# A change to a kernel

A Trainium2 kernel in Tile. Each change is traced through the code before it is run; then its result is given, and at the end why.

## The inputs

From the reference program:

~~~python
D_MODEL = 2048
BATCH = 1
SEQ = 256
DEPTH = 2
HEAD_DIM = 64
HALF_DIM = HEAD_DIM // 2
N_MIXERS = 4
N_HEADS_PER_MIXER = 8
MIX_WIDTH = N_MIXERS * N_HEADS_PER_MIXER * HEAD_DIM
IN_COLS = 4 * MIX_WIDTH + N_HEADS_PER_MIXER
N_QK_NORMED = 3
ROPE_THETA = 10000.0
RMS_EPS = 1e-6
Q_BLOCK = 128
DILATED_SEGMENTS = ((128, 1), (512, 4), (2048, 16))
MOBA_BLOCK = 256
MOBA_TOPK = 3
MOBA_Q_CHUNK = 64
NEG = -1e30
SCALE = HEAD_DIM ** -0.5
kernel_name = "hybrid_parallel_heads_dilated_stickbreak_moba_fox"
_drawn_inputs = setup_inputs
def setup_inputs(seed: int = 0) -> dict:
    key = jax.random.key(seed)
    ks = jax.random.split(key, 7)
    x = jax.random.normal(ks[0], (BATCH, SEQ, D_MODEL), jnp.float32)
    norm_gain = 1.0 + 0.02 * jax.random.normal(ks[1], (DEPTH, D_MODEL), jnp.float32)
    w_in = jax.random.normal(ks[2], (DEPTH, D_MODEL, IN_COLS), jnp.float32) * D_MODEL ** -0.5
    q_norm_gain = 1.0 + 0.02 * jax.random.normal(ks[3], (DEPTH, N_QK_NORMED, HEAD_DIM), jnp.float32)
    k_norm_gain = 1.0 + 0.02 * jax.random.normal(ks[4], (DEPTH, N_QK_NORMED, HEAD_DIM), jnp.float32)
    forget_bias = jax.random.uniform(ks[5], (DEPTH, N_HEADS_PER_MIXER), jnp.float32, 1.0, 5.0)
    w_out = jax.random.normal(ks[6], (DEPTH, MIX_WIDTH, D_MODEL), jnp.float32) * MIX_WIDTH ** -0.5
    return {"x": x, "norm_gain": norm_gain, "w_in": w_in, "q_norm_gain": q_norm_gain,
            "k_norm_gain": k_norm_gain, "forget_bias": forget_bias, "w_out": w_out}
def setup_inputs(seed=0):
    import zlib
    import numpy as np
    out = dict(_drawn_inputs(seed))
    spreads = {}
    factors = {'norm_gain': 5.144, 'q_norm_gain': 8.0, 'k_norm_gain': 8.0}
    for name, (base, spread) in spreads.items():
        noise = np.random.default_rng([zlib.crc32(name.encode()), seed]).standard_normal(out[name].shape)
        drawn = base * np.exp(spread * noise) if base else spread * noise
        out[name] = __import__('jax').numpy.asarray(drawn.astype(out[name].dtype))
    for name, factor in factors.items():
        out[name] = (out[name] * factor).astype(out[name].dtype)
    return out
~~~

## The kernel

This version passes the check below. Lines that stand in the diff are not repeated here, as marked.

~~~python
import math
from contextlib import ExitStack
import numpy as np
import concourse.bass as bass
import concourse.tile as tile
from concourse import mybir
from concourse._compat import with_exitstack
from concourse.masks import make_identity
F32 = mybir.dt.float32
F32R = mybir.dt.float32r
AF = mybir.ActivationFunctionType
OP = mybir.AluOpType
AX = mybir.AxisListType
P = 128
D_MODEL = 2048
SEQ = 256
DEPTH = 2
HD = 64
NH = 8
MIXW = 2048
KT = D_MODEL // P
CW = 512
NT = SEQ // P
EPS = 1e-6
SCALE = HD ** -0.5
NEG = -1e30
AUG = HD + 2
A, B, C, D = range(4)
IN_ORDER = [
    ("q", A), ("k", A), ("v", A),
    ("q", C), ("k", C), ("v", C),
    ("g", A), ("q", D), ("k", D), ("v", D),
    ("g", C), ("q", B), ("k", B), ("v", B),
    ("g", D), ("g", B),
]
# ... lines 36 to 42 stand in the diff
        for s in range(4):
            units += [(c, s, 0), (c, s, 1)]
    o = len(IN_ORDER)
    for c in (0, 1):
        for s in range(3):
            units += [(o + c, s, 0), (o + c, s, 1)]
    for c in (0, 1):
        units += [(o + c, 3, 0), (o + c, 3, 1)]
    for c in (2, 3):
# ... lines 52 to 77 stand in the diff
    ROWS = [(UNITS[2 * i][0], UNITS[2 * i][1], UNITS[2 * i][2]) for i in range(NU // 2)]
    raw, wh, wl = {}, {}, {}
    def load_raw(i):
        if i >= len(ROWS):
            return
        l, c, s = ROWS[i]
        t = raw_p.tile([P, 4, CW], F32, tag="raw", name=f"raw{i}")
        if i == 0:
            for h in range(4):
                nc.sync.dma_start(t[:, h, :], w_all[l, c, s, :, h, :])
                if h == 1:
                    load_xt(0)
        else:
            nc.sync.dma_start(t, w_all[l, c, s])
        raw[i] = t
    def split(u):
        if u >= NU:
# ... lines 95 to 102 stand in the diff
                V.tensor_sub(b[:, j, :], r[:, j, :], a[:, j, :])
        else:
            S.activation(a, r[:, 2 * h:2 * h + 2, :], AF.Copy)
            V.tensor_sub(b, r[:, 2 * h:2 * h + 2, :], a)
        wh[u], wl[u] = a, b
        if h == 1:
            raw.pop(u // 2)
    ident = const.tile([P, P], F32, name="ident")
    ones = const.tile([P, SEQ], F32, name="ones")
    rope_sb = const.tile([P, 2, NT, HD], F32, name="rope_sb")
    mask_sb = const.tile([P, N_MASK], F32, name="mask_sb")
    gain_sb = const.tile([P, DEPTH, KT], F32, name="gain_sb")
    wf_sb = const.tile([P, DEPTH, KT, NH], F32, name="wf_sb")
    fb_sb = const.tile([NH, DEPTH], F32, name="fb_sb")
    x_sb = big.tile([P, NT, D_MODEL], F32, name="x_sb")
    xh = big.tile([P, KT, SEQ], F32R, name="xh")
    xl = big.tile([P, KT, SEQ], F32R, name="xl")
    yh = big.tile([P, KT, SEQ], F32R, name="yh")
    yl = big.tile([P, KT, SEQ], F32R, name="yl")
# ... lines 122 to 136 stand in the diff
        S.activation(a, v, AF.Ln)
        S.activation(y, a, AF.Exp, scale=-0.5)
        V.scalar_tensor_tensor(a, y, -0.5, v, op0=OP.mult, op1=OP.mult)
        V.tensor_mul(a, a, y)
# ... lines 141 to 159 stand in the diff
        V.tensor_scalar(v, ssq, 1.0 / D_MODEL, EPS, op0=OP.mult, op1=OP.add)
        y = rsqrt_of(v, NT, f"r{l}")
# ... lines 162 to 191 stand in the diff
        gk = lay.tile([P, 3, 2, 2, HD], F32, tag="qkg", name=f"qkg{l}", bufs=1)
        nc.sync.dma_start(gk, qk_gain[l])
        tb = lay.tile([P, 2, 2, 2, NT, HD], F32, tag="tabs", name=f"tabs{l}", bufs=1)
        for n in range(2):
            for j in range(2):
                for a in range(2):
                    g = gk[:, n, j, a, :].unsqueeze(1).to_broadcast([P, NT, HD])
                    G.tensor_mul(tb[:, n, j, a], rope_sb[:, a], g)
        tabs[l] = (gk, tb)
    st = {}
    def get(l, m):
        return st.setdefault((l, m), {})
# ... lines 204 to 222 stand in the diff
        V.tensor_mul(v, ss, r2)
        V.tensor_scalar(v, v, 1.0 / HD, EPS, op0=OP.mult, op1=OP.add)
# ... lines 225 to 382 stand in the diff
            for i in range(2):
                for t, (a, b) in enumerate(((0, 128), (128, 384))):
                    mk = dil_m[:, a:b] if m == A else cau_m[:, 256 - (b - a):256]
# ... lines 386 to 465 stand in the diff
        l, c, s, h = UNITS[u]
        a, b = wh.pop(u), wl.pop(u)
# ... lines 468 to 476 stand in the diff
                k = 4 * OUT_MIX[s] + 2 * h + j
                hi, lo = yh, yl
# ... lines 479 to 484 stand in the diff
                    w = slice(cb * P, (cb + 1) * P)
                    T.matmul(o, lhsT=a[:, j, w], rhs=hi[:, k, :], start=first and cb % 2 == 0, stop=False,
                             skip_group_check=True)
                    T.matmul(o, lhsT=a[:, j, w], rhs=lo[:, k, :], start=False, stop=False, skip_group_check=True)
                    T.matmul(o, lhsT=b[:, j, w], rhs=hi[:, k, :], start=False, stop=last and cb % 2 == 1,
                             skip_group_check=True)
            else:
                for t in range(NT):
                    ts = slice(t * P, (t + 1) * P)
# ... lines 494 to 512 stand in the diff
    for s in range(1, 3):
        load_xt(s)
    load_raw(1)
    for s in range(3, 5):
        load_xt(s)
    make_identity(nc, ident)
    G.memset(ones, 1.0)
# ... lines 520 to 528 stand in the diff
    for u in range(NU):
        l, c, s, h = UNITS[u]
        lu = u % len(LU)
        if u % 2 == 0:
            load_raw(u // 2 + LA_RAW)
        if u == 0:
            for t in range(NT):
                nc.sync.dma_start(x_sb[:, t, :], x_tok[t])
            nc.sync.dma_start(rope_sb, rope)
            nc.sync.dma_start(wf_sb, wf)
            nc.sync.dma_start(fb_sb, f_bias)
            nc.sync.dma_start(mask_sb, masks)
        if u + LA_SPLIT < NU:
            split(u + LA_SPLIT)
        if u < 6:
            k = 2 * (u + 2)
            if u + 5 < 8:
# ... lines 546 to 561 stand in the diff
    cos, sin = np.cos(ang).astype(np.float32), np.sin(ang).astype(np.float32)
    both = np.stack([np.concatenate([cos, cos], 1), np.concatenate([-sin, sin], 1)])
    return np.ascontiguousarray(both.reshape(2, NT, P, HD).transpose(2, 0, 1, 3))
def _masks():
    p = np.arange(P)
    rows = []
    def blocks(f):
        q0 = f(p[:, None], np.arange(P)[None, :])
        q1 = f(P + p[:, None], np.arange(SEQ)[None, :])
        return np.concatenate([q0, q1], 1)
    def dilated(q, k):
        d = q - k
        n = sum(((d >= 0) & (d % dil == 0) & (d // dil <= w // dil)).astype(np.float64)
                for w, dil in ((128, 1), (512, 4), (2048, 16)))
        return np.where(n > 0, np.log(np.maximum(n, 1.0)) / SCALE, NEG)
# ... lines 577 to 582 stand in the diff
        np.asarray(t) for t in (x, norm_gain, w_in, q_norm_gain, k_norm_gain, forget_bias, w_out))
    x2 = x.reshape(SEQ, D_MODEL)
    nin = len(IN_ORDER)
    w_all = np.empty((DEPTH, nin + 4, 4, P, 4, CW), np.float32)
    for l in range(DEPTH):
        for c, (kind, m) in enumerate(IN_ORDER):
            col = KIND[kind] * MIXW + m * NH * HD
            w_all[l, c] = w_in[l, :, col:col + CW].reshape(4, 4, P, CW).transpose(0, 2, 1, 3)
        for c in range(4):
            w = w_out[l, :, c * CW:(c + 1) * CW].reshape(4, 4, P, CW).transpose(0, 2, 1, 3)
            w_all[l, nin + c] = w[OUT_MIX]
    g = np.stack([q_norm_gain, k_norm_gain], 2)
    g = np.stack([g, np.concatenate([g[..., HD // 2:], g[..., :HD // 2]], -1)], 3)
    return {
        "x_tok": np.ascontiguousarray(x2.reshape(NT, P, D_MODEL)),
        "x_tr": np.ascontiguousarray(x2.T.reshape(KT, P, SEQ).transpose(1, 0, 2)),
        "w_all": w_all,
        "wf": np.ascontiguousarray(w_in[:, :, 4 * MIXW:].reshape(DEPTH, KT, P, NH).transpose(2, 0, 1, 3)),
        "gain": np.ascontiguousarray(norm_gain.reshape(DEPTH, KT, P).transpose(2, 0, 1)),
        "qk_gain": np.ascontiguousarray(np.broadcast_to(g[:, None], (DEPTH, P, 3, 2, 2, HD))),
        "f_bias": np.ascontiguousarray(forget_bias.T),
        "rope": _rope_tables(),
        "masks": _masks(),
    }
def kernel(**inputs):
    import concourse.bacc as _bacc
    from concourse.bass_utils import run_bass_kernel_spmd as _run
    nc = _bacc.Bacc("TRN2", target_bir_lowering=False, num_devices=1, dynamic_dma_scratch_size=1024)
    arrays, args = {}, []
    for name, a in _layout(**inputs).items():
        arrays[f"in_{name}_dram"] = a
        args.append(nc.dram_tensor(f"in_{name}_dram", a.shape, mybir.dt.from_np(a.dtype), kind="ExternalInput").ap())
    args.append(nc.dram_tensor("out_0_dram", (NT, P, D_MODEL), F32, kind="ExternalOutput").ap())
    with tile.TileContext(nc) as tc:
        hybrid_kernel(tc, *args)
    r = _run(nc, [arrays], core_ids=[0])
    return r.results[0]["out_0_dram"].reshape(1, SEQ, D_MODEL)
~~~

## The check

Each version is built for the chip and then run in the instruction-level simulator with its race detector on. The run must end, and the outputs must be finite and agree with the reference within bounds. A version can fail by a data race, a semaphore race, a deadlock, NaN or inf, wrong values, a read of memory that it has not written, or a refusal by the build. The simulator fills memory that was never written with NaN and refuses most reads of bytes that still belong to an earlier tile. Tile gives a tile its slot at its first write; tiles of one tag take their slots in the order in which the code first writes them, while other ready work may be reordered; a deadlock over slots is found when the kernel is built.

## Change 1, to the kernel above

~~~diff
--- before.py
+++ after.py
@@ -36,7 +36,7 @@
 KIND = {"q": 0, "k": 1, "v": 2, "g": 3}
 OUT_MIX = [A, C, D, B]
 NORM_IDX = {A: 0, C: 1, D: 2}
-N_MASK = 384 + 256 + 384
+N_MASK = 384 + 256 + 384 + NH
 def units_of_layer():
     units = []
     for c in range(len(IN_ORDER)):
@@ -52,26 +52,87 @@
         for s in range(4):
             units += [(o + c, s, 0), (o + c, s, 1)]
     return units
+class Plan:
+    def __init__(self):
+        self.clock = {}
+        self.ready = {}
+        self.last = {}
+    def now(self):
+        return self.clock.get("T", 0.0)
+    def run(self, eng, cost, outs, ins):
+        start = self.clock.get(eng, 0.0)
+        for t in ins:
+            r, e = self.ready.get(t, (0.0, eng))
+            start = max(start, r + (0.0 if e == eng else 0.06))
+        for t in outs:
+            start = max(start, self.last.get(t, 0.0))
+        end = start + cost
+        self.clock[eng] = end
+        for t in outs:
+            self.ready[t] = (end, eng)
+        for t in (*outs, *ins):
+            self.last[t] = max(self.last.get(t, 0.0), end)
+def _tile_of(a):
+    t = getattr(a, "tensor", None)
+    return None if t is None else t.name
+class Engine:
+    def __init__(self, plan, eng, name):
+        self.plan, self.eng, self.name = plan, eng, name
+    def __getattr__(self, op):
+        f = getattr(self.eng, op)
+        def call(*args, **kw):
+            r = f(*args, **kw)
+            aps = [a for a in (*args, *kw.values()) if _tile_of(a)]
+            outs = [kw[k] for k in ("out", "accum_out") if k in kw]
+            if "out" not in kw and args and _tile_of(args[0]):
+                outs.insert(0, args[0])
+            if not outs:
+                return r
+            names = {_tile_of(o) for o in outs}
+            ins = {_tile_of(a) for a in aps} - names
+            if any(a is not o and _tile_of(a) in names for a in aps for o in outs):
+                ins |= names
+            self.plan.run(self.name, self.cost(op, outs[0], aps, args, kw), names, ins)
+            return r
+        return call
+    def cost(self, op, out, aps, args, kw):
+        n = out.free_size()
+        if self.name == "T":
+            four = aps[-1].dtype == F32
+            if op == "transpose":
+                return 0.109
+            if "lhsT" in kw and kw["lhsT"].shape[-1] <= HD:
+                four = four / 2
+            return max(n, 256) * 0.000425 if not four else n * 0.00169 * four
+        if self.name == "S":
+            return 0.19 + n * 0.00087
+        if self.name == "G":
+            return 0.15 + n * 0.0023
+        if op == "tensor_tensor_reduce":
+            return 0.2 + n * 0.00104
+        if op == "tensor_tensor_scan":
+            return 0.2 + n * 0.00104
+        if op == "reduce_sum":
+            return 0.2 + max(a.free_size() for a in aps) * 0.00104
+        return 0.2 + n * (0.00052 if op in ("tensor_scalar_mul", "tensor_scalar") else 0.00104)
 @with_exitstack
 def hybrid_kernel(ctx, tc, x_tok, x_tr, w_all, wf, gain, qk_gain, f_bias, rope, masks, out):
     nc = tc.nc
-    V, S, G, T = nc.vector, nc.scalar, nc.gpsimd, nc.tensor
+    plan = Plan()
+    V, S, G, T = (Engine(plan, e, n) for e, n in ((nc.vector, "V"), (nc.scalar, "S"), (nc.gpsimd, "G"), (nc.tensor, "T")))
     const = ctx.enter_context(tc.tile_pool(name="const", bufs=1))
     raw_p = ctx.enter_context(tc.tile_pool(name="raw", bufs=3))
-    wh_p = ctx.enter_context(tc.tile_pool(name="whp", bufs=3))
-    wl_p = ctx.enter_context(tc.tile_pool(name="wlp", bufs=3))
     big = ctx.enter_context(tc.tile_pool(name="big", bufs=1))
     lay = ctx.enter_context(tc.tile_pool(name="lay", bufs=1))
-    qk_p = ctx.enter_context(tc.tile_pool(name="qkp", bufs=2))
-    v_p = ctx.enter_context(tc.tile_pool(name="vp", bufs=2))
-    tmp_p = ctx.enter_context(tc.tile_pool(name="tmp", bufs=5))
-    qkt_p = ctx.enter_context(tc.tile_pool(name="qktp", bufs=2))
-    pr_p = ctx.enter_context(tc.tile_pool(name="prp", bufs=2))
-    o_p = ctx.enter_context(tc.tile_pool(name="op", bufs=2))
+    work = ctx.enter_context(tc.tile_pool(name="work", bufs=1))
     sm_p = ctx.enter_context(tc.tile_pool(name="sm", bufs=4))
+    ATT, WB = 4, 3
     proj = ctx.enter_context(tc.tile_pool(name="proj", bufs=4, space=bass.MemoryType.PSUM))
-    att = ctx.enter_context(tc.tile_pool(name="att", bufs=4, space=bass.MemoryType.PSUM))
+    att = ctx.enter_context(tc.tile_pool(name="att", bufs=ATT, space=bass.MemoryType.PSUM))
     ctx.enter_context(tc.manual_schedule())
+    rings = {t: (work, n, []) for t, n in dict(q=2, k=2, v=2, tmp=5, gs=4, qkt0=2, qkt1=2, p=2, be=1, pt=2, o=2, wh=WB, wl=WB).items()}
+    rings["att"] = (att, ATT, [])
+    rings["proj"] = (proj, 4, [])
     LU = units_of_layer()
     UNITS = [(l, *u) for l in range(DEPTH) for u in LU]
     NU = len(UNITS)
@@ -95,8 +156,8 @@
             return
         h = u % 2
         r = raw[u // 2]
-        a = wh_p.tile([P, 2, CW], F32R, tag="wh", name=f"wh{u}")
-        b = wl_p.tile([P, 2, CW], F32R, tag="wl", name=f"wl{u}")
+        a = new("wh", (P, 2, CW), f"wh{u}", F32R)
+        b = new("wl", (P, 2, CW), f"wl{u}", F32R)
         if u == 0:
             for j in range(2):
                 S.activation(a[:, j, :], r[:, j, :], AF.Copy)
@@ -122,15 +183,18 @@
     dil_m = mask_sb[:, 0:384]
     cau_m = mask_sb[:, 384:640]
     str_m = mask_sb[:, 640:1024]
+    sel = mask_sb[:, 1024:1024 + NH]
     xt_in = {}
+    flags = set()
     def load_xt(s):
-        t = tmp_p.tile([P, 2, SEQ], F32, tag="tmp", name=f"xt{s}")
+        t = new("tmp", (P, 2, SEQ), f"xt{s}")
         nc.sync.dma_start(t, x_tr[:, 2 * s:2 * s + 2, :])
         xt_in[s] = t
     def split_x(src, kt, l):
         g = gain_sb[:, l, kt:kt + 1]
         S.activation(xh[:, kt, :], src, AF.Copy, scale=g)
         V.scalar_tensor_tensor(xl[:, kt, :], src, g, xh[:, kt, :], op0=OP.mult, op1=OP.subtract)
+        flags.add((l, "x", kt))
     def rsqrt_of(v, n, name):
         y = sm_p.tile([P, n], F32, tag=f"rsq_y{n}", name=f"{name}_y")
         a = sm_p.tile([P, n], F32, tag=f"rsq_a{n}", name=f"{name}_a")
@@ -141,19 +205,62 @@
         V.scalar_tensor_tensor(y, a, 1.5, y, op0=OP.add, op1=OP.mult)
         return y
     tasks = []
-    flags = set()
-    def spawn(g):
-        tasks.append([g, 0])
+    PAIRS = 3
+    res = {"pairs": 0}
+    TOL = 0.3
+    BEHIND = (2.5, 4.0)
+    behind = [0.0]
+    def spawn(g, first=False):
+        at = sum(t[2] for t in tasks) if first else len(tasks)
+        tasks.insert(at, [g, None, first])
     def run_tasks():
+        moved = False
         for t in list(tasks):
-            if t[1] > 0:
-                t[1] -= 1
+            behind[0] = BEHIND[t[2]]
+            if t[1] is not None and not t[1]():
                 continue
+            moved = True
             try:
-                w = next(t[0])
-                t[1] = (w or 1) - 1
+                t[1] = next(t[0])
             except StopIteration:
                 tasks.remove(t)
+        return moved
+    def advance():
+        if not run_tasks():
+            plan.clock["T"] = plan.now() + 0.2
+            assert plan.now() < 5000, [(t[0].__name__, t[0].gi_frame.f_lineno, t[0].gi_frame.f_locals.get("nm")) for t in tasks]
+    def coming(names, tol):
+        return all(plan.ready.get(n, (0.0, ""))[0] <= plan.now() + tol for n in names)
+    def pe(*aps, **need):
+        names = [_tile_of(a) for a in aps]
+        return lambda: coming(names, 0.0) and room(0.0, **need)
+    def vs(*aps, **need):
+        names = [_tile_of(a) for a in aps]
+        return lambda: (coming(names, TOL) and room(TOL, **need)
+                        and all(plan.clock.get(e, 0.0) <= plan.now() + behind[0] for e in "VS"))
+    def new(tag, shape, name, dtype=F32):
+        pool, bufs, live = rings[tag]
+        assert len(live) < bufs or live[-bufs][1], (tag, name)
+        t = pool.tile(list(shape), dtype, tag=tag, name=name, bufs=bufs)
+        if len(live) >= bufs:
+            plan.last[_tile_of(t)] = plan.last.get(live[-bufs][0], 0.0)
+        live.append([_tile_of(t), False])
+        owner[_tile_of(t)] = live[-1]
+        return t
+    def done(*ts):
+        for t in ts:
+            owner[_tile_of(t)][1] = True
+    def room(tol, **need):
+        for tag, n in need.items():
+            _, bufs, live = rings[tag]
+            for i in range(n):
+                j = len(live) + i - bufs
+                if j >= 0 and not (live[j][1] and plan.last.get(live[j][0], 0.0) <= plan.now() + tol):
+                    return False
+        return True
+    owner = {}
+    def bank(name, shape=(P, CW)):
+        return new("att", shape, name)
     rr = {}
     def token_scale(l, ssq):
         v = sm_p.tile([P, NT], F32, tag="rv", name=f"rv{l}")
@@ -162,30 +269,31 @@
         r = lay.tile([P, 2, NT], F32, tag="r", name=f"r{l}", bufs=2)
         V.tensor_copy(r[:, 0, :], y)
         V.tensor_mul(r[:, 1, :], y, y)
-        dg = tmp_p.tile([P, NT, P], F32, tag="tmp", name=f"dg{l}")
+        dg = new("tmp", (P, NT, P), f"dg{l}")
         for t in range(NT):
             V.tensor_scalar_mul(dg[:, t, :], ident, r[:, 0, t:t + 1])
         rr[l] = [r, None, dg]
     def token_rows(l):
         dg = rr[l][2]
-        ps = att.tile([P, CW], F32, tag="att", name=f"rb_ps{l}")
+        ps = bank(f"rb_ps{l}")
         for t in range(NT):
             T.matmul(ps[:, t * P:(t + 1) * P], lhsT=ones[:, 0:P], rhs=dg[:, t, :], start=True, stop=True)
         rb = lay.tile([P, SEQ], F32, tag="rb", name=f"rb{l}", bufs=2)
         S.activation(rb, ps[:, 0:SEQ], AF.Copy)
+        done(ps, dg)
         rr[l][1] = rb
     def first_scale():
         ss = sm_p.tile([P, NT], F32, tag="ssx", name="ssx0")
         sp = sm_p.tile([P, NT, 4], F32, tag="ssp", name="ssp0", bufs=2)
         for c in range(4):
             for t in range(NT):
-                sq = tmp_p.tile([P, CW], F32, tag="tmp", name=f"sq0_{c}{t}")
+                sq = new("tmp", (P, CW), f"sq0_{c}{t}")
                 S.activation(sq, x_sb[:, t, c * CW:(c + 1) * CW], AF.Square, accum_out=sp[:, t, c:c + 1])
-            if c % 2:
-                yield
+                done(sq)
+            yield vs(sp, tmp=2)
         V.reduce_sum(ss, sp, axis=AX.X)
         token_scale(0, ss)
-        yield
+        yield pe(rr[0][2], att=1)
         token_rows(0)
     tabs = {}
     def rope_tables(l):
@@ -204,19 +312,24 @@
     def evac_qk(l, m, j, ps):
         s = get(l, m)
         nm = f"{'qk'[j]}{l}{m}"
+        yield lambda: l in rr
+        yield vs(rr[l][0], *ps, **{"qk"[j]: 1})
         r, rb, _ = rr[l]
         if m == B:
-            x = qk_p.tile([P, NT, CW], F32, tag="qk"[j], name=nm)
+            x = new("qk"[j], (P, NT, CW), nm)
             for t in range(NT):
                 S.activation(x[:, t, :], ps[t], AF.Copy, scale=r[:, 0, t:t + 1])
+            done(*ps)
             s["qk"[j]] = x
             return
         ss = sm_p.tile([P, NT, NH], F32, tag="ss", name=f"ss{nm}")
         for t in range(NT):
-            sq = tmp_p.tile([P, CW], F32, tag="tmp", name=f"sq{nm}{t}")
+            yield vs(tmp=1)
+            sq = new("tmp", (P, CW), f"sq{nm}{t}")
             S.activation(sq, ps[t], AF.Square)
             V.reduce_sum(ss[:, t, :], sq.rearrange("p (h d) -> p h d", h=NH), axis=AX.X)
-        yield
+            done(sq)
+        yield vs(ss)
         r2 = r[:, 1, :].unsqueeze(2).to_broadcast([P, NT, NH])
         r1 = r[:, 0, :].unsqueeze(2).to_broadcast([P, NT, NH])
         v = sm_p.tile([P, NT, NH], F32, tag="vv", name=f"vv{nm}")
@@ -225,158 +338,189 @@
         y = rsqrt_of(v.rearrange("p t h -> p (t h)"), NT * NH, f"rn{nm}")
         f = sm_p.tile([P, NT, NH], F32, tag="ff", name=f"ff{nm}")
         V.tensor_mul(f, y.rearrange("p (t h) -> p t h", t=NT), r1)
-        yield
+        yield vs(f)
+        yield lambda: m != D or (l, "cum") in rr
         gk, tb = tabs[l]
         n = NORM_IDX[m]
         w = AUG if m == D else HD
-        x = qk_p.tile([P, NT, NH, w], F32, tag="qk"[j], name=nm)
+        yield vs(**{"qk"[j]: 1}, tmp=2 if m == D else 0)
+        x = new("qk"[j], (P, NT, NH, w), nm)
         raws = []
         for t in range(NT):
-            z = x[:, t] if m != D else tmp_p.tile([P, NH, HD], F32, tag="tmp", name=f"z{nm}{t}")
+            z = x[:, t] if m != D else new("tmp", (P, NH, HD), f"z{nm}{t}")
             V.tensor_mul(z, ps[t].rearrange("p (h d) -> p h d", h=NH),
                          f[:, t, :].unsqueeze(2).to_broadcast([P, NH, HD]))
             raws.append(z)
-        yield
+        done(*ps)
         for t in range(NT):
             z = raws[t]
+            yield vs(z, tmp=0 if m == D else 1)
             if m == D:
                 G.tensor_mul(x[:, t, :, 0:HD], z, gk[:, n, j, 0, :].unsqueeze(1).to_broadcast([P, NH, HD]))
+                done(z)
                 if t == 0:
                     G.memset(x[:, :, :, HD + j:HD + j + 1], 1.0)
                     V.tensor_scalar_mul(x[:, :, :, HD + 1 - j], rr[l, "cum"], (1.0 if j == 0 else -1.0) / SCALE)
             else:
-                mm = tmp_p.tile([P, NH, HD], F32, tag="tmp", name=f"m{nm}{t}")
+                mm = new("tmp", (P, NH, HD), f"m{nm}{t}")
                 G.tensor_mul(mm.rearrange("p h (a d) -> p h a d", a=2),
                              z.rearrange("p h (a d) -> p h a d", a=2)[:, :, ::-1, :],
                              tb[:, n, j, 1, t].rearrange("p (a d) -> p a d", a=2).unsqueeze(1)
                              .to_broadcast([P, NH, 2, HD // 2]))
                 G.tensor_mul(z, z, tb[:, n, j, 0, t].unsqueeze(1).to_broadcast([P, NH, HD]))
                 G.tensor_add(z, z, mm)
-            yield
+                done(mm)
         s["qk"[j]] = x if m == D else x.rearrange("p t h d -> p t (h d)")
     def evac_v(l, m, ps):
+        yield lambda: l in rr
+        yield vs(*ps, v=1)
         s = get(l, m)
-        x = v_p.tile([P, NT, CW], F32, tag="v", name=f"v{l}{m}")
+        x = new("v", (P, NT, CW), f"v{l}{m}")
         for t in range(NT):
             S.activation(x[:, t, :], ps[t], AF.Copy, scale=rr[l][0][:, 0, t:t + 1])
+        done(*ps)
         s["v"] = x
-        return
-        yield
     def evac_g(l, m, ps):
         s = get(l, m)
+        yield lambda: l in rr and rr[l][1] is not None
         rb = rr[l][1]
+        yield vs(rb, *ps, gs=2)
         gs = []
         for b in range(2):
-            g = tmp_p.tile([P, 2, SEQ], F32, tag="gs", name=f"gs{l}{m}{b}", bufs=4)
+            g = new("gs", (P, 2, SEQ), f"gs{l}{m}{b}")
             V.tensor_mul(g, ps[b].rearrange("p (j t) -> p j t", j=2), rb.unsqueeze(1).to_broadcast([P, 2, SEQ]))
             gs.append(g)
-        yield
+        done(*ps)
+        yield vs(*gs, tmp=2)
         sg = []
         for b in range(2):
-            t = tmp_p.tile([P, 2, SEQ], F32, tag="tmp", name=f"sg{l}{m}{b}")
+            t = new("tmp", (P, 2, SEQ), f"sg{l}{m}{b}")
             S.activation(t, gs[b], AF.Sigmoid)
             sg.append(t)
         if m != D and m != B:
             S.preload_act_table_set("natural_log_exp_and_others")
         for b in range(2):
             V.tensor_mul(gs[b], gs[b], sg[b])
-        yield
-        while (l, m, "o") not in flags:
-            yield
+        done(*sg)
+        yield lambda: (l, m, "o") in flags
         o = s["o"]
         for b in range(2):
+            yield vs(gs[b], o)
             sl = slice(4 * m + 2 * b, 4 * m + 2 * b + 2)
             V.tensor_mul(gs[b], gs[b], o[:, 2 * b:2 * b + 2, :])
             S.activation(yh[:, sl, :], gs[b], AF.Copy)
             V.tensor_sub(yl[:, sl, :], gs[b], yh[:, sl, :])
-            yield
+            flags.update((l, "y", k) for k in range(4 * m + 2 * b, 4 * m + 2 * b + 2))
+            done(gs[b])
+        done(o)
     def forget(l):
-        fh = lay.tile([P, KT, NH], F32R, tag="fh", name=f"fh{l}")
-        fl = lay.tile([P, KT, NH], F32R, tag="fl", name=f"fl{l}")
-        V.tensor_copy(fh, wf_sb[:, l])
-        V.tensor_sub(fl, wf_sb[:, l], fh)
-        yield
-        ps = att.tile([P, CW], F32, tag="att", name=f"f_ps{l}")
+        ff = lay.tile([P, KT, 2 * NH], F32R, tag="ff2", name=f"ff{l}")
+        V.tensor_copy(ff[:, :, 0:NH], wf_sb[:, l])
+        V.tensor_sub(ff[:, :, NH:2 * NH], wf_sb[:, l], ff[:, :, 0:NH])
+        yield pe(ff, att=1)
+        ps = bank(f"f_ps{l}")
         for k in range(KT):
-            T.matmul(ps[0:NH, 0:SEQ], lhsT=fh[:, k, :], rhs=xh[:, k, :], start=(k == 0), stop=False)
-            T.matmul(ps[0:NH, 0:SEQ], lhsT=fh[:, k, :], rhs=xl[:, k, :], start=False, stop=False)
-            T.matmul(ps[0:NH, 0:SEQ], lhsT=fl[:, k, :], rhs=xh[:, k, :], start=False, stop=(k == KT - 1))
-            if k % 4 == 3:
-                yield
-        u = tmp_p.tile([NH, SEQ], F32, tag="tmp", name=f"fu{l}")
-        e = tmp_p.tile([NH, SEQ], F32, tag="tmp", name=f"fe{l}")
-        V.tensor_mul(u, ps[0:NH, 0:SEQ], rr[l][1][0:NH, :])
-        V.tensor_scalar(u, u, fb_sb[:, l:l + 1], None, op0=OP.add)
-        yield
+            T.matmul(ps[0:2 * NH, 0:SEQ], lhsT=ff[:, k, :], rhs=xh[:, k, :], start=(k == 0), stop=False)
+            T.matmul(ps[0:2 * NH, 0:SEQ], lhsT=ff[:, k, :], rhs=xl[:, k, :], start=False, stop=(k == KT - 1))
+            if k % 4 == 3 and k < KT - 1:
+                yield pe()
+        yield lambda: l in rr and rr[l][1] is not None
+        yield vs(ps, rr[l][1], tmp=1)
+        w = new("tmp", (2 * NH, SEQ), f"fw{l}")
+        V.tensor_mul(w, ps[0:2 * NH, 0:SEQ], rr[l][1][0:2 * NH, :])
+        done(ps)
+        yield pe(w, att=1)
+        ps = bank(f"g_ps{l}")
+        T.matmul(ps[0:NH, 0:SEQ], lhsT=sel[0:2 * NH], rhs=w, start=True, stop=True)
+        done(w)
+        yield vs(ps, tmp=2)
+        u = new("tmp", (NH, SEQ), f"fu{l}")
+        e = new("tmp", (NH, SEQ), f"fe{l}")
+        V.tensor_scalar(u, ps[0:NH, 0:SEQ], fb_sb[:, l:l + 1], None, op0=OP.add)
+        done(ps)
         S.activation(e, u, AF.Abs)
         S.activation(e, e, AF.Exp, scale=-1.0)
         S.activation(e, e, AF.Ln, bias=1.0)
-        yield
+        yield vs(e)
         V.tensor_scalar_min(u, u, 0.0)
         V.tensor_sub(u, u, e)
         V.tensor_tensor_scan(e, ones[0:NH, :], u, 0.0, op0=OP.mult, op1=OP.add)
-        yield
-        ps = att.tile([P, CW], F32, tag="att", name=f"cum_ps{l}")
+        done(u)
+        yield pe(e, att=1)
+        ps = bank(f"cum_ps{l}")
         for t in range(NT):
             T.transpose(ps[:, t * NH:(t + 1) * NH], e[:, t * P:(t + 1) * P], ident[0:NH, 0:NH])
+        done(e)
+        yield vs(ps)
         cum = lay.tile([P, NT, NH], F32, tag="cum", name=f"cum{l}")
         V.tensor_copy(cum, ps[:, 0:NT * NH].rearrange("p (t h) -> p t h", t=NT))
+        done(ps)
         rr[l, "cum"] = cum
     def pair(l, m, hp):
         s = get(l, m)
         nm = f"{l}{m}{hp}"
+        yield pe(s["q"], s["k"], att=2 if m == D else 1)
         if m == D:
             qk = []
             for i in range(2):
                 h = 2 * hp + i
-                ps = att.tile([P, CW], F32, tag="att", name=f"t{nm}{i}")
+                ps = bank(f"t{nm}{i}")
                 for j in range(2):
                     for t in range(NT):
                         T.transpose(ps[0:AUG, j * SEQ + t * P:j * SEQ + (t + 1) * P], s["qk"[j]][:, t, h, :], ident)
                 qk.append(ps)
-            yield
+            if hp == 3:
+                done(s["q"], s["k"])
+            yield vs(*qk, qkt0=1, qkt1=1)
             cp = []
             for i in range(2):
-                z = qkt_p.tile([P, CW], F32, tag=f"qkt{i}", name=f"qkt{nm}{i}")
+                z = new(f"qkt{i}", (P, CW), f"qkt{nm}{i}")
                 if i == 0:
                     S.activation(z[0:AUG], qk[i][0:AUG], AF.Copy)
                 else:
                     V.tensor_copy(z[0:AUG], qk[i][0:AUG])
                 cp.append((z, 0, AUG))
+            done(*qk)
         else:
-            ps = att.tile([P, CW], F32, tag="att", name=f"t{nm}")
+            ps = bank(f"t{nm}")
             for j in range(2):
                 for t in range(NT):
                     T.transpose(ps[:, j * SEQ + t * P:j * SEQ + (t + 1) * P],
                                 s["qk"[j]][:, t, hp * P:(hp + 1) * P], ident)
-            yield
-            z = qkt_p.tile([P, CW], F32, tag="qkt0", name=f"qkt{nm}")
+            if hp == 3:
+                done(s["q"], s["k"])
+            yield vs(ps, qkt0=1)
+            z = new("qkt0", (P, CW), f"qkt{nm}")
             S.activation(z, ps, AF.Copy)
+            done(ps)
             cp = [(z, 0, HD), (z, HD, P)]
-        yield
-        sc = [att.tile([P, CW], F32, tag="att", name=f"s{nm}{i}") for i in range(2)]
+        yield pe(*[c[0] for c in cp], att=2)
+        sc = [bank(f"s{nm}{i}") for i in range(2)]
         for t in range(NT):
             for i in range(2):
                 z, a, b = cp[i]
                 w = (t + 1) * P
                 T.matmul(sc[i][:, t * P:t * P + w], lhsT=z[a:b, t * P:(t + 1) * P],
                          rhs=z[a:b, SEQ:SEQ + w], start=True, stop=True)
-        yield
-        p = pr_p.tile([P, 2, 388], F32, tag="p", name=f"p{nm}")
+        done(*[c[0] for c in cp])
+        yield vs(*sc, p=1)
+        p = new("p", (P, 2, 388), f"p{nm}")
         if m == B:
             for i in range(2):
                 V.tensor_add(p[:, i, 0:384], sc[i][:, 0:384], str_m)
-            yield
-            be = pr_p.tile([P, 2, 388], F32, tag="be", name=f"be{nm}", bufs=1)
+            done(*sc)
+            yield vs(p, be=1)
+            be = new("be", (P, 2, 388), f"be{nm}")
             S.activation(be[:, :, 0:384], p[:, :, 0:384], AF.Sigmoid, scale=SCALE)
             S.activation(p[:, :, 0:384], p[:, :, 0:384], AF.Sigmoid, scale=-SCALE)
-            yield
+            yield vs(p, be)
             for i in range(2):
                 for a, b in ((0, 128), (128, 384)):
                     r = p[:, i, a:b][:, ::-1]
                     V.tensor_tensor_scan(r, r, ones[:, 0:b - a], 1.0, op0=OP.mult, op1=OP.min)
             V.memset(p[:, :, 384:385], 1.0)
             V.tensor_mul(p[:, :, 0:384], be[:, :, 0:384], p[:, :, 1:385])
+            done(be)
         else:
             mx = sm_p.tile([P, 4], F32, tag="mx", name=f"mx{nm}")
             de = sm_p.tile([P, 4], F32, tag="de", name=f"de{nm}")
@@ -386,80 +530,89 @@
                     V.tensor_tensor_reduce(out=p[:, i, a:b], in0=sc[i][:, a:b], in1=mk, op0=OP.add, op1=OP.max,
                                            scale=1.0, scalar=-3e38, accum_out=mx[:, 2 * i + t:2 * i + t + 1])
             V.tensor_scalar_mul(mx, mx, -SCALE)
-            yield
+            done(*sc)
+            yield vs(mx)
             for i in range(2):
                 for t, (a, b) in enumerate(((0, 128), (128, 384))):
                     c = slice(2 * i + t, 2 * i + t + 1)
                     S.activation(p[:, i, a:b], p[:, i, a:b], AF.Exp, bias=mx[:, c], scale=SCALE, accum_out=de[:, c])
-            yield
+            yield vs(de)
             V.reciprocal(de, de)
             for i in range(2):
                 for t, (a, b) in enumerate(((0, 128), (128, 384))):
                     V.tensor_scalar_mul(p[:, i, a:b], p[:, i, a:b], de[:, 2 * i + t:2 * i + t + 1])
-        yield
-        pt_ps = [att.tile([P, CW], F32, tag="att", name=f"pt{nm}{i}") for i in range(2)]
+        yield pe(p, att=2)
+        pt_ps = [bank(f"pt{nm}{i}") for i in range(2)]
         for i in range(2):
             for c in range(3):
                 T.transpose(pt_ps[i][:, c * P:(c + 1) * P], p[:, i, c * P:(c + 1) * P], ident)
-        yield
-        pt = pr_p.tile([P, 2, 384], F32, tag="pt", name=f"ptb{nm}")
+        done(p)
+        yield vs(*pt_ps, pt=1)
+        pt = new("pt", (P, 2, 384), f"ptb{nm}")
         S.activation(pt[:, 0, :], pt_ps[0][:, 0:384], AF.Copy)
         V.tensor_copy(pt[:, 1, :], pt_ps[1][:, 0:384])
-        yield
-        ops = att.tile([P, CW], F32, tag="att", name=f"o{nm}")
+        done(*pt_ps)
+        yield pe(pt, s["v"], att=1)
+        ops = bank(f"o{nm}")
         v = s["v"]
         for kb in range(2):
             for i in range(2):
-                vs = v[:, kb, (2 * hp + i) * HD:(2 * hp + i + 1) * HD]
-                T.matmul(ops[i * HD:(i + 1) * HD, kb * P:SEQ], lhsT=vs,
+                vh = v[:, kb, (2 * hp + i) * HD:(2 * hp + i + 1) * HD]
+                T.matmul(ops[i * HD:(i + 1) * HD, kb * P:SEQ], lhsT=vh,
                          rhs=pt[:, i, 0:256] if kb == 0 else pt[:, i, 256:384], start=(kb == 0), stop=(kb == 1))
-        yield
+        done(pt)
+        if hp == 3:
+            done(v)
+        yield vs(ops, o=1 if hp == 0 else 0)
         if hp == 0:
-            s["o"] = o_p.tile([P, 4, SEQ], F32, tag="o", name=f"o{l}{m}")
+            s["o"] = new("o", (P, 4, SEQ), f"o{l}{m}")
         S.activation(s["o"][:, hp, :], ops[:, 0:SEQ], AF.Copy)
+        done(ops)
+        res["pairs"] -= 1
         if hp == 3:
             flags.add((l, m, "o"))
-    def attention(l, m, gap):
-        while not all(k in get(l, m) for k in "qkv"):
-            yield
+    def attention(l, m):
+        yield lambda: all(k in get(l, m) for k in "qkv")
         for hp in range(4):
+            yield lambda: res["pairs"] < PAIRS
+            res["pairs"] += 1
             spawn(pair(l, m, hp))
-            for _ in range(gap):
-                yield
     def out_chunk(l, c, ps):
+        yield vs(*ps)
         for t in range(NT):
             xs = x_sb[:, t, c * CW:(c + 1) * CW]
             V.tensor_add(xs, xs, ps[t])
             if l == DEPTH - 1:
                 nc.sync.dma_start(out[t, :, c * CW:(c + 1) * CW], xs)
+        done(*ps)
         if l == DEPTH - 1:
             return
-        yield
-        tp = []
         for b in range(2):
-            pt = att.tile([P, 2, SEQ], F32, tag="att", name=f"xt{l}{c}{b}")
+            yield pe(x_sb, att=1)
+            pt = bank(f"xt{l}{c}{b}", (P, 2, SEQ))
             for j in range(2):
                 k = 4 * c + 2 * b + j
                 for t in range(NT):
                     T.transpose(pt[:, j, t * P:(t + 1) * P], x_sb[:, t, k * P:(k + 1) * P], ident)
-            tp.append(pt)
-        for b in range(2):
+            yield vs(pt)
             for j in range(2):
-                split_x(tp[b][:, j, :], 4 * c + 2 * b + j, l + 1)
-        yield
+                split_x(pt[:, j, :], 4 * c + 2 * b + j, l + 1)
+            done(pt)
+        yield vs(tmp=2)
         if c == 0:
             rr["ssp"] = sm_p.tile([P, NT, 4], F32, tag="ssp", name=f"ssp{l + 1}", bufs=2)
         sp = rr["ssp"]
         for t in range(NT):
-            sq = tmp_p.tile([P, CW], F32, tag="tmp", name=f"sqx{l}{c}{t}")
+            sq = new("tmp", (P, CW), f"sqx{l}{c}{t}")
             S.activation(sq, x_sb[:, t, c * CW:(c + 1) * CW], AF.Square, accum_out=sp[:, t, c:c + 1])
+            done(sq)
         if c == 3:
-            yield
+            yield vs(sp, tmp=1)
             ss = sm_p.tile([P, NT], F32, tag="ssx", name=f"ssx{l + 1}")
             V.reduce_sum(ss, sp, axis=AX.X)
             S.preload_act_table_set("natural_log_exp_and_others")
             token_scale(l + 1, ss)
-            yield
+            yield pe(rr[l + 1][2], att=1)
             token_rows(l + 1)
     banks = {}
     def unit(u):
@@ -468,9 +621,12 @@
         out_c = c >= len(IN_ORDER)
         key = (l, c)
         if key not in banks:
-            banks[key] = [proj.tile([P, CW], F32, tag="proj", name=f"pj{l}_{c}_{i}") for i in range(2)]
+            while not room(1e9, proj=2):
+                advance()
+            banks[key] = [new("proj", (P, CW), f"pj{l}_{c}_{i}") for i in range(2)]
         ps = banks[key]
         for j in range(2):
+            run_tasks()
             first = s == 0 and h == 0 and j == 0
             last = s == 3 and h == 1 and j == 1
             if out_c:
@@ -479,6 +635,8 @@
             else:
                 k = 4 * s + 2 * h + j
                 hi, lo = xh, xl
+            while (l, "y" if out_c else "x", k) not in flags:
+                advance()
             if not out_c and IN_ORDER[c][0] == "g":
                 for cb in range(4):
                     o = ps[cb // 2][:, (cb % 2) * SEQ:(cb % 2 + 1) * SEQ]
@@ -494,19 +652,20 @@
                     T.matmul(ps[t], lhsT=hi[:, k, ts], rhs=a[:, j, :], start=first, stop=False)
                     T.matmul(ps[t], lhsT=hi[:, k, ts], rhs=b[:, j, :], start=False, stop=False)
                     T.matmul(ps[t], lhsT=lo[:, k, ts], rhs=a[:, j, :], start=False, stop=last)
+        done(a, b)
         if s == 3 and h == 1:
             ps = banks.pop(key)
             if out_c:
-                spawn(out_chunk(l, c - len(IN_ORDER), ps))
+                spawn(out_chunk(l, c - len(IN_ORDER), ps), True)
                 return
             kind, m = IN_ORDER[c]
             if kind in "qk":
-                spawn(evac_qk(l, m, KIND[kind], ps))
+                spawn(evac_qk(l, m, KIND[kind], ps), True)
             elif kind == "v":
-                spawn(evac_v(l, m, ps))
-                spawn(attention(l, m, {A: 5, B: 5, C: 6, D: 6}[m]))
+                spawn(evac_v(l, m, ps), True)
+                spawn(attention(l, m))
             else:
-                spawn(evac_g(l, m, ps))
+                spawn(evac_g(l, m, ps), True)
     S.preload_act_table_set("natural_log_exp_and_others")
     nc.sync.dma_start(gain_sb, gain)
     load_raw(0)
@@ -520,9 +679,11 @@
     split(0)
     for j in range(2):
         split_x(xt_in[0][:, j, :], j, 0)
+    done(xt_in[0])
     split(1)
     split_x(xt_in[1][:, 0, :], 2, 0)
     split_x(xt_in[1][:, 1, :], 3, 0)
+    done(xt_in[1])
     LA_RAW = 2
     LA_SPLIT = 2
     sched = {}
@@ -546,16 +707,16 @@
                 load_xt(u + 5)
             split_x(xt_in[u + 2][:, 0, :], k, 0)
             split_x(xt_in[u + 2][:, 1, :], k + 1, 0)
+            done(xt_in[u + 2])
         if u == 2:
             spawn(first_scale())
         if lu == 3:
             rope_tables(l)
         if lu == 16:
             spawn(forget(l))
-        run_tasks()
         unit(u)
     while tasks:
-        run_tasks()
+        advance()
 def _rope_tables():
     inv = (1.0 / (np.float32(10000.0) ** (np.arange(0, HD, 2, dtype=np.float32) / np.float32(HD)))).astype(np.float32)
     ang = np.arange(SEQ, dtype=np.float32)[:, None] * inv[None, :]
@@ -577,6 +738,7 @@
     rows.append(blocks(dilated))
     rows.append(np.where(P + p[:, None] >= np.arange(SEQ)[None, :], 0.0, NEG))
     rows.append(blocks(lambda q, k: np.where(k < q, 0.0, NEG)))
+    rows.append(np.where(p[:, None] % NH == np.arange(NH)[None, :], 1.0, 0.0))
     return np.ascontiguousarray(np.concatenate(rows, 1).astype(np.float32))
 def _layout(x, norm_gain, w_in, q_norm_gain, k_norm_gain, forget_bias, w_out):
     x, norm_gain, w_in, q_norm_gain, k_norm_gain, forget_bias, w_out = (
~~~

### Trace

1. Hunks in order.
   - `N_MASK` gains 8 columns, read as `sel`.
   - `Plan` and `Engine` wrap V, S, G and T with a build-time cost model.
   - The work pools merge into `work`, with a `bufs` count per tag in `rings`.
   - `split`, `load_xt`, `dg` and `sq` allocate through `new`.
   - Tasks yield predicates (`pe`, `vs`) in place of trip counts, and `done` marks slots.
   - `forget` packs hi and lo into `ff` and adds a `sel` matmul.
   - `pair` and `attention` run under `PAIRS = 3`.
   - `unit` waits on `proj` room and on `x`/`y` flags.
   - `_masks` gains the selector block.

2. Selector shapes. The mask blocks are 384 + 256 + 384 + 8 = 1032 columns, and `N_MASK` = 1032. `sel[0:16]` is [16, 8], one where p % 8 equals the column. `lhsT=ff[:, k, :]` is [128, 16], so PSUM rows 0-7 hold the hi sum and rows 8-15 the lo sum, each over xh and xl. `w` covers those 16 rows, scaled by `rr[l][1][0:16]`. The second matmul gives rows h and h+8 added in `ps[0:8, 0:256]`: the old three products plus lo×lo. Start and stop sit on the first and last matmul of a whole bank; the Trainium skill's PSUM page requires the start on the first matmul of an accumulation group. Masks arrive by DMA at u = 0; `forget` spawns at lu = 16.

3. Space in bytes per partition.
   - const: 512 + 1024 + 1024 + 4128 + 128 + 1024 + 32 = 7872.
   - big: 5 × 16384 = 81920. raw: 24576. wh and wl: 24576.
   - lay: 3072 + 4096 + 64 + 2048 + 1024 + 64 = 10368.
   - Rest of work: 16896 + 8192 + 10240 + 8192 + 8192 + 6208 + 3104 + 6144 + 8192 = 75360.
   - sm: 2112.

   The sum is 226784. 224 KiB less the 1024 scratch the kernel asks for is 228352. `ff` (1024) equals the old `fh` plus `fl`, so growth over the passing version is 32. PSUM is 4 + 4 banks. It fits.

4. Can the assert in `new` fire where no predicate guards it? For `wh`, at u the split of u+2 finds `live[-3]` = wh(u-1), marked by `done(a, b)` at the end of unit u-1. For `tmp`, xt0..xt4 fill five slots; xt5, xt6 and xt7 at u = 0, 1, 2 need xt0, xt1, xt2, done in the prologue (twice) and at u = 0. The first trip of `first_scale` runs unguarded at u = 2: `sq0_00` needs xt3 (done at u = 1) and `sq0_01` needs xt4, whose `done(xt_in[u + 2])` stands before `spawn(first_scale())`. Later trips wait for `tmp=2`. `proj` is guarded by `room(1e9, proj=2)`. Each remaining `new` directly follows a yield naming its tag.

5. Does a predicate get checked just before its allocation? `run_tasks` does `if t[1] is not None and not t[1](): continue` and then `next(t[0])`, so no other task allocates in between. `evac_qk` asks for its q or k slot again before `new`.

6. Could `vs` be shadowed in `pair`? The old local `vs = v[...]` is renamed `vh`, so the closure is used. `new`, `owner` and `flags` are bound before the first `load_xt` or `split` call.

7. Slot deadlock over `att`. Take three pairs: 1 and 2 hold `qkt0` and wait for two banks, 3 holds a transpose bank at position n-1 and waits for `qkt0`. Pair 1 needs n-4 and n-3, which are free; it issues scores and at once runs `done(*[c[0] for c in cp])`, so pair 3 evacuates n-1 and pair 2 follows. At the next stage two pairs hold `p` and the third holds its score banks; pair 1 takes the two older banks and `done(p)` releases the third. The list puts lower pairs first. `forget` holds one bank while waiting for `tmp`; tmp holders that want a bank (`dg`) finish first, because `forget` waits for `rr[l][1] is not None`, set after `done(ps, dg)`. The cycle does not close.

8. `s["o"]` is made by hp 0 only. Could hp 1 reach it first while hp 0 waits for `o=1`? The o order is A, C, D, B in two slots. D needs A's o marked by `evac_g`; gate A is chunk 6 and v of D is chunk 9, at about 21 modelled µs per chunk. B needs C's, gate C at chunk 10 against v of B at 13. Layer 1 starts after every y flag of layer 0 is set. No printed condition makes hp 0 wait there, though timing rather than a lock keeps it so.

9. Could hp 3 set `(l, m, "o")` before hp 2 has written its plane? hp 3 starts only after an earlier pair ends, and hp 2 stands before it in the list with the same predicates and earlier operands. Overtaking would have to cross every stage; no step was found that allows it. The same ordering covers `done(s["q"], s["k"])` and `done(v)`. At most three pairs are live, so `mx` and `de` with four buffers suffice.

10. Flags. Unit u < 8 of layer 0 reads k = 2u and 2u+1; the split runs to 2u+5 before it. Layer 1 x flags come from `split_x` in `out_chunk`. y flags are 4m+2b and 4m+2b+1; the unit reads `4 * OUT_MIX[s] + 2 * h + j`, and for s = 3 (B) that is 4 to 7. `xh` of layer 0 is not overwritten before `forget(0)` has issued its reads, because D's q and k wait for cum and chunk 0's output needs D's y.

11. D's augmented tile: columns 0-63 are written by G, HD+j by memset, HD+1-j from cum, all before `s["qk"[j]]` is set, and `attention` waits for that key. G touches no PSUM: `z` is SBUF, written by V.

12. `advance` adds 0.2 when nothing moves, with an assert at 5000. About 21 µs per chunk over 40 chunks is near 840, so idle time has room. The wrapper passes operands through unchanged. It reads `.tensor`, `free_size` and `dtype` on whole tiles; whether the builder offers them is not settled by the printed lines.

13. Weighing: the selector arithmetic is right, the rings are guarded, and Tile still derives ordering from the issued program. The riskiest new access is `s["o"]` across concurrent pairs, held by list order and by `vs(ops, o=1 if hp == 0 else 0)`. The remaining doubt is a build-time assert or a slot cycle. The forecast is a pass.

Verdict before the run: it passes the check (chance of passing: 82 in 100).

### Result

The version passed the check.

## Why change 1 passed

A near version was refused by the build:

~~~text
ValueError: Not enough space for pool "sm" with 3.0625 kb per partition, max_allocated=0 in MemoryType.SB. There was 2.4375 kb per partition left
  Pool allocated at kernel.py:130
  line 781, in kernel: hybrid_kernel(tc, *args)
~~~

From that version to this one (the hunks that bear on the fault; 15 others are left out):

~~~diff
--- before.py
+++ after.py
@@ -123,15 +123,13 @@
     const = ctx.enter_context(tc.tile_pool(name="const", bufs=1))
     raw_p = ctx.enter_context(tc.tile_pool(name="raw", bufs=3))
-    wh_p = ctx.enter_context(tc.tile_pool(name="whp", bufs=3))
-    wl_p = ctx.enter_context(tc.tile_pool(name="wlp", bufs=3))
     big = ctx.enter_context(tc.tile_pool(name="big", bufs=1))
     lay = ctx.enter_context(tc.tile_pool(name="lay", bufs=1))
     work = ctx.enter_context(tc.tile_pool(name="work", bufs=1))
-    sm_p = ctx.enter_context(tc.tile_pool(name="sm", bufs=6))
-    ATT = 4
+    sm_p = ctx.enter_context(tc.tile_pool(name="sm", bufs=4))
+    ATT, WB = 4, 3
     proj = ctx.enter_context(tc.tile_pool(name="proj", bufs=4, space=bass.MemoryType.PSUM))
     att = ctx.enter_context(tc.tile_pool(name="att", bufs=ATT, space=bass.MemoryType.PSUM))
     ctx.enter_context(tc.manual_schedule())
-    rings = {t: (work, n, []) for t, n in dict(q=2, k=2, v=2, tmp=5, gs=4, qkt0=2, qkt1=2, p=2, be=1, pt=2, o=2).items()}
+    rings = {t: (work, n, []) for t, n in dict(q=2, k=2, v=2, tmp=5, gs=4, qkt0=2, qkt1=2, p=2, be=1, pt=2, o=2, wh=WB, wl=WB).items()}
     rings["att"] = (att, ATT, [])
     rings["proj"] = (proj, 4, [])
@@ -411,28 +411,26 @@
             S.activation(yh[:, sl, :], gs[b], AF.Copy)
             V.tensor_sub(yl[:, sl, :], gs[b], yh[:, sl, :])
+            flags.update((l, "y", k) for k in range(4 * m + 2 * b, 4 * m + 2 * b + 2))
             done(gs[b])
         done(o)
     def forget(l):
-        ff = lay.tile([P, KT, 32], F32R, tag="ff2", name=f"ff{l}")
+        ff = lay.tile([P, KT, 2 * NH], F32R, tag="ff2", name=f"ff{l}")
         V.tensor_copy(ff[:, :, 0:NH], wf_sb[:, l])
         V.tensor_sub(ff[:, :, NH:2 * NH], wf_sb[:, l], ff[:, :, 0:NH])
-        V.memset(ff[:, :, 2 * NH:32].bitcast(F32), 0.0)
         yield pe(ff, att=1)
         ps = bank(f"f_ps{l}")
-        for i in range(KT // 4):
-            for z, x in enumerate((xh, xl)):
-                for g in range(4):
-                    k = 4 * i + g
-                    T.matmul(ps[32 * g:32 * g + 32, 0:SEQ], lhsT=ff[:, k, :], rhs=x[:, k, :],
-                             start=(i == 0 and z == 0), stop=(i == KT // 4 - 1 and z == 1))
-        while l not in rr or rr[l][1] is None:
-            yield vs()
+        for k in range(KT):
+            T.matmul(ps[0:2 * NH, 0:SEQ], lhsT=ff[:, k, :], rhs=xh[:, k, :], start=(k == 0), stop=False)
+            T.matmul(ps[0:2 * NH, 0:SEQ], lhsT=ff[:, k, :], rhs=xl[:, k, :], start=False, stop=(k == KT - 1))
+            if k % 4 == 3 and k < KT - 1:
+                yield pe()
+        yield lambda: l in rr and rr[l][1] is not None
         yield vs(ps, rr[l][1], tmp=1)
-        w = new("tmp", (P, SEQ), f"fw{l}")
-        V.tensor_mul(w, ps[:, 0:SEQ], rr[l][1])
+        w = new("tmp", (2 * NH, SEQ), f"fw{l}")
+        V.tensor_mul(w, ps[0:2 * NH, 0:SEQ], rr[l][1][0:2 * NH, :])
         done(ps)
         yield pe(w, att=1)
         ps = bank(f"g_ps{l}")
-        T.matmul(ps[0:NH, 0:SEQ], lhsT=sel, rhs=w, start=True, stop=True)
+        T.matmul(ps[0:NH, 0:SEQ], lhsT=sel[0:2 * NH], rhs=w, start=True, stop=True)
         done(w)
         yield vs(ps, tmp=2)
~~~

SBUF space is where this could most easily have broken, and the builder's space check decides it: the pools together may not exceed the partition.

In the near version, `sm` stood at `bufs=6`. Its tags, each rounded up to 32 bytes, take 512 bytes per buffer, and `ssp` adds two buffers of 32. That gives 6 × 512 + 64 = 3136 bytes, the message's 3.0625 kb. Only 2496 (2.4375 kb) were left, so it was 640 short.

Two edits bear on this:
- `sm_p = ctx.enter_context(tc.tile_pool(name="sm", bufs=4))` lowers the need to 2112.
- `ff = lay.tile([P, KT, 2 * NH], F32R, tag="ff2", name=f"ff{l}")` replaces a 32-column tile, 1024 bytes instead of 2048, which raises the space left to 3520.

Moving `wh` and `wl` into `work` keeps 2 × 3 × 4096 bytes and changes nothing. The margin is now 1408. By the same arithmetic either edit alone leaves 384 bytes; neither was run alone. The kernel before the change had `bufs=4`, and its `fh` and `fl` took 512 bytes each, so the change grew only the mask, by 32 bytes.

On a chip. No chip run of this version is shown, and a pass in the simulator leaves that open.

The trace in hindsight. The forecast was right. Step 3 decided it: the byte sum, with `sm` correctly at 2112, `ff` at 1024 and growth of 32, all recounted.

One number there is false: "228352" as the limit. The near layout sums to 225696 before `sm`, yet 2496 were left, so the usable limit is 228192. The slack is 1408, not 1568, and the conclusion stands.

The pass settles, for this build and simulation, the doubts about `new`'s assert, the `att` cycle (step 7), the `s["o"]` order (steps 8 and 9) and the wrapper's attributes (step 12). Steps 8 and 9 rested on modelled timing and list order rather than a lock, and step 12 left the attributes open.

To carry over. When a change packs tiles together or alters `bufs` in a nearly full SBUF, add up every pool in bytes with the largest tile of each tag rounded up to 32, multiply by `bufs`, and leave, besides the DMA scratch, a few hundred bytes for space the kernel does not name.
